# A change to a kernel

A Trainium2 kernel in Tile. Each change is traced through the code before it is run; then its result is given, and at the end why.

## The inputs

From the reference program:

~~~python
D_MODEL = 2048
BATCH = 1
SEQ = 256
DEPTH = 2
DEC_BATCH = 8
DEC_SEQ = 1
PAST_LEN = 2048
PAGE_SIZE = 128
N_MIXERS = 2
N_CONV_LAYERS = (DEPTH + 1) // N_MIXERS
N_HGRN_LAYERS = DEPTH // N_MIXERS
D_CONV = D_MODEL
CONV_WIDTH = 31
HGRN_EXPAND = 128
HGRN_HEADS = D_MODEL // HGRN_EXPAND
HGRN_DK = HGRN_EXPAND
HGRN_DV = D_MODEL // HGRN_HEADS
CHUNK = 64
D_FF = 5632
FFN_WIDTH = 3
EPS = 1e-6
kernel_name = "hybrid_conformer_hgrn2_convffn_step"
_drawn_inputs = setup_inputs
def setup_inputs(seed: int = 0) -> dict:
    key = jax.random.key(seed)
    ks = jax.random.split(key, 32)
    def nrm(k, shape, scale):
        return jax.random.normal(k, shape, dtype=jnp.float32) * scale
    D = D_MODEL
    return {
        'x_prompt': nrm(ks[0], (BATCH, SEQ, D), 1.0),
        'x_sample': nrm(ks[1], (DEC_BATCH, DEC_SEQ, D), 1.0),
        'state_conv': nrm(ks[2], (N_CONV_LAYERS, DEC_BATCH, CONV_WIDTH - 1, D_CONV), 0.5),
        'state_hgrn': nrm(ks[3], (N_HGRN_LAYERS, DEC_BATCH, HGRN_HEADS, HGRN_DK, HGRN_DV), 0.3),
        'state_ffn': nrm(ks[4], (DEPTH, DEC_BATCH, FFN_WIDTH - 1, 2 * D_FF), 1.0),
        'norm_mix': 1.0 + nrm(ks[5], (DEPTH, D), 0.02),
        'norm_ffn': 1.0 + nrm(ks[6], (DEPTH, D), 0.02),
        'norm_final': 1.0 + nrm(ks[7], (D,), 0.02),
        'conv_w_pw1': nrm(ks[8], (N_CONV_LAYERS, D, 2 * D_CONV), D ** -0.5),
        'conv_b_pw1': nrm(ks[9], (N_CONV_LAYERS, 2 * D_CONV), 0.02),
        'conv_w_dw': nrm(ks[10], (N_CONV_LAYERS, CONV_WIDTH, D_CONV), CONV_WIDTH ** -0.5),
        'conv_b_dw': nrm(ks[11], (N_CONV_LAYERS, D_CONV), 0.02),
        'conv_ln_g': 1.0 + nrm(ks[12], (N_CONV_LAYERS, D_CONV), 0.02),
        'conv_ln_b': nrm(ks[13], (N_CONV_LAYERS, D_CONV), 0.02),
        'conv_w_pw2': nrm(ks[14], (N_CONV_LAYERS, D_CONV, D), D_CONV ** -0.5),
        'conv_b_pw2': nrm(ks[15], (N_CONV_LAYERS, D), 0.02),
        'hgrn_w_q': nrm(ks[16], (N_HGRN_LAYERS, D, HGRN_HEADS * HGRN_DK), D ** -0.5),
        'hgrn_w_f': nrm(ks[17], (N_HGRN_LAYERS, D, HGRN_HEADS * HGRN_DK), D ** -0.5),
        'hgrn_w_i': nrm(ks[18], (N_HGRN_LAYERS, D, HGRN_HEADS * HGRN_DV), D ** -0.5),
        'hgrn_w_g': nrm(ks[19], (N_HGRN_LAYERS, D, D), D ** -0.5),
        'hgrn_w_o': nrm(ks[20], (N_HGRN_LAYERS, D, D), D ** -0.5),
        'hgrn_lb_raw': nrm(ks[21], (N_HGRN_LAYERS, HGRN_HEADS * HGRN_DK), 1.0),
        'hgrn_norm_g': 1.0 + nrm(ks[22], (N_HGRN_LAYERS, D), 0.02),
        'ffn_w_up': nrm(ks[23], (DEPTH, D, 2 * D_FF), D ** -0.5),
        'ffn_w_dw': nrm(ks[24], (DEPTH, FFN_WIDTH, 2 * D_FF), FFN_WIDTH ** -0.5),
        'ffn_b_dw': nrm(ks[25], (DEPTH, 2 * D_FF), 0.02),
        'ffn_w_down': nrm(ks[26], (DEPTH, D_FF, D), D_FF ** -0.5),
    }
def setup_inputs(seed=0):
    import zlib
    import numpy as np
    out = dict(_drawn_inputs(seed))
    spreads = {}
    factors = {'norm_final': 7.904,
     'conv_ln_g': 3.535,
     'conv_ln_b': 3.67,
     'hgrn_norm_g': 22.235,
     'ffn_b_dw': 2.981,
     'norm_ffn': 2.761,
     'conv_b_pw2': 4.614}
    for name, (base, spread) in spreads.items():
        noise = np.random.default_rng([zlib.crc32(name.encode()), seed]).standard_normal(out[name].shape)
        drawn = base * np.exp(spread * noise) if base else spread * noise
        out[name] = __import__('jax').numpy.asarray(drawn.astype(out[name].dtype))
    for name, factor in factors.items():
        out[name] = (out[name] * factor).astype(out[name].dtype)
    return out
~~~

## The kernel

This version passes the check below. Parts that the changes do not touch are left out, as marked.

~~~python
from contextlib import ExitStack
import concourse.bass as bass
import concourse.tile as tile
from concourse import mybir
from concourse._compat import with_exitstack
F32 = mybir.dt.float32
F32R = mybir.dt.float32r
I32 = mybir.dt.int32
AF = mybir.ActivationFunctionType
ALU = mybir.AluOpType
AX = mybir.AxisListType
PSUM = bass.MemoryType.PSUM
DRAM = bass.MemoryType.DRAM
P = 128
D = 2048
KT = D // P
SEQ = 256
NB = 8
T = SEQ + NB
CW = 31
HEADS = 16
DFF = 5632
FT = DFF // P
CHUNKS = 4
FC = FT // CHUNKS
EPS = 1e-6
LV = [0, 1, 2, 4, 8, 16, 32]
_FIELDS = [
# ... lines 29 to 32 left out
COL, NPAR = {}, 0
# ... lines 34 to 36 left out
NATIVE = {("pw1", n) for n in range(2 * KT)} | {("pw2", 0), ("pw2", 1)}
AHEAD = 2
LOADS = 4
GATE_AFTER = (3, 4, 6, 7, 9, 10, 12, 13, 15)
# ... lines 41 to 48 left out
def kernel_body(ctx: ExitStack, tc: tile.TileContext, a: dict):
    nc = tc.nc
    vec, act, pe = nc.vector, nc.scalar, nc.tensor
    ctx.enter_context(tc.manual_schedule(engines={mybir.EngineType.PE, mybir.EngineType.Activation, mybir.EngineType.DVE}))
    cp = ctx.enter_context(tc.tile_pool(name="cp", bufs=1))
    sp = ctx.enter_context(tc.tile_pool(name="sp", bufs=1))
    wp = ctx.enter_context(tc.tile_pool(name="wp", bufs=3))
    ps = ctx.enter_context(tc.tile_pool(name="ps", bufs=5, space=PSUM))
    def bank(name):
        return ps.tile([P, 512], F32, tag="pt", name=name)
    xall = cp.tile([P, KT, T], F32, tag="x", name="x")
    x = [xall[:, k, :] for k in range(KT)]
    par = cp.tile([P, NPAR], F32, tag="par", name="par")
    cst = cp.tile([P, P + len(LV) * 64], F32, tag="cst", name="cst")
    ones = cp.tile([P, P], F32, tag="ones", name="ones")
# ... lines 64 to 66 left out
    ident = cst[:, :P]
    def pcol(name, i):
        c = COL[name] + i
        return par[:, c : c + 1]
# ... lines 71 to 74 left out
    def ffn_order(layer):
        ups = [[(f"up{layer}", j) for f in range(c * FC, c * FC + FC) for j in (f, FT + f)] for c in range(CHUNKS)]
        dns = [[(f"dn{layer}", c * KT + n) for n in range(KT)] for c in range(CHUNKS)]
        seq = ups[0]
        for c in range(1, CHUNKS):
            seq = seq + ups[c] + dns[c - 1]
        return seq + dns[-1]
# ... lines 82 to 86 left out
    cnt = dict(load=0, hi=0, lo=0, use=0)
    def depth(key):
        return FC if key[0].startswith("dn") else KT
    def load(between=None):
        if cnt["load"] < len(order):
            key = order[cnt["load"]]
            w = wp.tile([P, KT, P], F32, tag="w", name=f"w_{key[0]}_{key[1]}")
# ... lines 94 to 102 left out
    def split_hi():
        if cnt["hi"] < len(order):
            key = order[cnt["hi"]]
            cnt["hi"] += 1
            if key in NATIVE:
                parts[key] = (raw.pop(key), None)
                return
            kk = depth(key)
            wh = wp.tile([P, KT, P], F32R, tag="wh", name=f"wh_{key[0]}_{key[1]}")
            act.copy(wh[:, :kk, :], raw[key][:, :kk, :])
            parts[key] = (wh, None)
    def split_lo():
        if cnt["lo"] < len(order):
            key = order[cnt["lo"]]
            cnt["lo"] += 1
            if key in NATIVE:
                return
            kk = depth(key)
            wl = wp.tile([P, KT, P], F32R, tag="wl", name=f"wl_{key[0]}_{key[1]}")
            wh = parts[key][0]
            vec.tensor_tensor(out=wl[:, :kk, :], in0=raw.pop(key)[:, :kk, :], in1=wh.bitcast(F32)[:, :kk, :], op=ALU.subtract)
            parts[key] = (wh, wl)
    def upto(what, fn, i):
        while cnt[what] < min(i, len(order)):
            fn()
    todo = [([], [], []) for _ in range(12)]
    def later(slots, fn, last=False, first=False):
        todo[slots][0 if first else 2 if last else 1].append(fn)
    def turn():
        todo.append(([], [], []))
        return todo.pop(0)
    def flush():
        for _ in range(len(todo)):
            for fns in turn():
                for fn in fns:
                    fn()
    def step(pt, ww, k, last, rhs, full):
        wh, wl = ww
        if wl is None:
            pe.matmul(pt[:, :T], wh[:, k, :], full[k], start=(k == 0), stop=last)
            return
        rh, rl = rhs[k]
        pe.matmul(pt[:, :T], wh[:, k, :], rh, start=(k == 0), stop=False)
        pe.matmul(pt[:, :T], wh[:, k, :], rl, start=False, stop=False)
        pe.matmul(pt[:, :T], wl[:, k, :], rh, start=False, stop=last)
    def slot(keys, rhs, full=None, ahead=AHEAD):
# ... lines 149 to 151 left out
        for key in keys:
# ... lines 153 to 168 left out
        return [pt for pt, _ in pts]
    def rsqrt(y, v, t):
        yi = y.bitcast(I32)
        vec.tensor_scalar(out=yi, in0=v.bitcast(I32), scalar1=1, scalar2=None, op0=ALU.arith_shift_right)
        vec.tensor_scalar(out=yi, in0=yi, scalar1=-1.0, scalar2=float(0x5F3759DF), op0=ALU.mult, op1=ALU.add)
        for _ in range(3):
            vec.tensor_tensor(out=t, in0=v, in1=y, op=ALU.mult)
            vec.scalar_tensor_tensor(out=t, in0=t, scalar=-0.5, in1=y, op0=ALU.mult, op1=ALU.mult)
            vec.scalar_tensor_tensor(out=y, in0=t, scalar=1.5, in1=y, op0=ALU.add, op1=ALU.mult)
    class Stats:
        def __init__(self, name):
            self.name, self.n = name, 0
            self.y = sp.tile([P, T], F32, tag="rstd", name=f"rstd_{name}", bufs=2)
        def square(self, src):
            sq = sp.tile([P, T], F32, tag="sq", name=f"sq_{self.name}_{self.n}", bufs=3)
            act.activation(sq, src, AF.Square)
            return sq
        def add(self, sq):
            if self.n == 0:
                self.acc = sp.tile([P, T], F32, tag="acc", name=f"acc_{self.name}")
                self.first = sq
            else:
                vec.tensor_tensor(out=self.acc, in0=self.first if self.n == 1 else self.acc, in1=sq, op=ALU.add)
            self.n += 1
        def finish(self, pt=None):
            if pt is None:
                pt = ps.tile([P, 512], F32, tag="st", name=f"st_{self.name}", bufs=1)
                pe.matmul(pt[:, :T], ones, self.acc, start=True, stop=True)
            v = sp.tile([P, T], F32, tag="nv", name=f"nv_{self.name}")
            t = sp.tile([P, T], F32, tag="nt", name=f"nt_{self.name}")
            vec.tensor_scalar(out=v, in0=pt[:, :T], scalar1=1.0 / D, scalar2=EPS, op0=ALU.mult, op1=ALU.add)
            rsqrt(self.y, v, t)
    def high(k, src, name, scale=None, h=None):
        if h is None:
            h = sp.tile([P, T], F32R, tag=f"h{k}", name=f"h_{name}_{k}")
        if scale is None:
            act.copy(h, src)
        else:
            act.activation(h, src, AF.Identity, scale=scale)
        return h
    def low(k, src, h, name, scale=None, lo=None):
        if lo is None:
            lo = sp.tile([P, T], F32R, tag=f"l{k}", name=f"l_{name}_{k}")
        if scale is None:
            vec.tensor_tensor(out=lo, in0=src, in1=h.bitcast(F32), op=ALU.subtract)
        else:
            vec.scalar_tensor_tensor(out=lo, in0=src, scalar=scale, in1=h.bitcast(F32), op0=ALU.mult, op1=ALU.subtract)
        return h, lo
    def residual(n, pt, st, hl, name, scale, bias=None):
        hold = {}
        def add():
            if bias is None:
                vec.tensor_tensor(out=x[n], in0=x[n], in1=pt[:, :T], op=ALU.add)
            else:
                vec.scalar_tensor_tensor(out=x[n], in0=pt[:, :T], scalar=bias, in1=x[n], op0=ALU.add, op1=ALU.add)
            if st is not None:
                hold["sq"] = st.square(x[n])
            if hl is not None:
                hl.append(high(n, x[n], name, scale(n)))
        def rest():
            if hl is not None:
                hl[n] = low(n, x[n], hl[n], name, scale(n))
            if st is not None:
                st.add(hold["sq"])
        later(0, add)
        later(0, rest, last=True)
    lb = cp.tile([P, KT], F32, tag="lb", name="lb")
    lbc = cp.tile([P, KT], F32, tag="lbc", name="lbc")
    def lower_bounds():
        r = par[:, COL["lb_raw"] : COL["lb_raw"] + KT].unsqueeze(2)
        e = cp.tile([P, KT, 1], F32, tag="e", name="e")
        vec.tensor_reduce(out=lb, in_=r, axis=AX.X, op=ALU.max)
        vec.tensor_tensor(out=e, in0=r, in1=lb.unsqueeze(2), op=ALU.subtract)
        act.activation(e, e, AF.Exp)
        vec.tensor_reduce(out=lb, in_=e, axis=AX.X, op=ALU.add)
        vec.reciprocal(lb, lb)
        vec.tensor_tensor(out=e, in0=e, in1=lb.unsqueeze(2), op=ALU.mult)
        vec.tensor_tensor(out=lb, in0=e[:, :, 0], in1=e[:, :, 0], op=ALU.subtract)
        vec.tensor_scalar(out=lbc, in0=lb, scalar1=-1.0, scalar2=1.0, op0=ALU.mult, op1=ALU.add)
    with ExitStack() as ph:
        gp = ph.enter_context(tc.tile_pool(name="gp", bufs=1))
        cstate = gp.tile([P, KT, CW - 1, NB], F32, tag="cstate", name="cstate")
# ... lines 251 to 258 left out
        for k in range(KT):
            sq = st.square(x[k])
            t = sp.tile([P, T], F32, tag=f"h{k}", name=f"xr{k}")
# ... lines 262 to 264 left out
        csum = gp.tile([P, KT, NB], F32, tag="csum", name="csum")
        ulast = gp.tile([P, KT, CW - 1 + NB], F32, tag="ulast", name="ulast")
        wall = par[:, COL["w_dw"] : COL["w_dw"] + KT * CW].rearrange("p (k j) -> p k j", j=CW)
        def conv_state():
            vec.tensor_tensor(out=cstate, in0=cstate, in1=wall[:, :, : CW - 1].unsqueeze(3).to_broadcast((P, KT, CW - 1, NB)),
                              op=ALU.mult)
            vec.tensor_reduce(out=csum, in_=cstate.rearrange("p k j b -> p k b j"), axis=AX.X, op=ALU.add)
        NM = 4
        c, m = [], {}
        def square(i):
            sq = m["sq", i] = sp.tile([P, T], F32, tag="sq", name=f"sq_ln_{i}", bufs=3)
            act.activation(sq, c[i], AF.Square)
        def summed(i):
            sq = m.pop(("sq", i))
            if i == 0:
                m["d"] = gp.tile([P, T], F32, tag="dsum", name="dsum")
                m["q"] = gp.tile([P, T], F32, tag="qsum", name="qsum")
                vec.tensor_copy(m["d"], c[i])
                vec.tensor_copy(m["q"], sq)
            else:
                vec.tensor_tensor(out=m["d"], in0=m["d"], in1=c[i], op=ALU.add)
                vec.tensor_tensor(out=m["q"], in0=m["q"], in1=sq, op=ALU.add)
        def sigmoid(i, pg):
            sg = m["sg", i] = gp.tile([P, T], F32, tag="sg", name=f"sg{i}", bufs=2)
            if i == 0:
                vec.tensor_tensor(out=sg, in0=pg[:, :T], in1=st.y, op=ALU.mult)
                pg = sg
            act.activation(sg, pg[:, :T], AF.Sigmoid, bias=pcol("b_pw1", KT + i))
        def glu(i, pa):
            sg = m.pop(("sg", i))
            u = gp.tile([P, T], F32, tag="u", name=f"u{i}", bufs=3)
            if i == 0:
                vec.tensor_tensor(out=u, in0=pa[:, :T], in1=st.y, op=ALU.mult)
                pa = u
            vec.scalar_tensor_tensor(out=u, in0=pa[:, :T], scalar=pcol("b_pw1", i), in1=sg, op0=ALU.add, op1=ALU.mult)
            m[i] = u
            ci = gp.tile([P, T], F32, tag=f"c{i}", name=f"c{i}")
            c.append(ci)
            act.activation(ci, u, AF.Identity, scale=pcol("w_dw", i * CW + CW - 1), bias=pcol("b_dw", i))
            act.copy(ulast[:, i, :], u[:, SEQ - CW + 1 :])
        def taps(i, lo, hi):
            u, ci = m[i], c[i]
            if hi == CW - 1:
                part = m["part", i] = gp.tile([P, T], F32, tag="part", name=f"part{i}", bufs=2)
# ... lines 309 to 329 left out
        def gathered(i):
            ci = c[i]
            if i == 1:
                m["s"] = sp.tile([P, T], F32, tag="acc", name="s0")
                vec.tensor_tensor(out=m["s"], in0=c[0], in1=c[1], op=ALU.add)
            elif 1 < i < NM:
                vec.tensor_tensor(out=m["s"], in0=m["s"], in1=ci, op=ALU.add)
            if i == NM - 1:
                later(0, centre, last=True)
            if i > NM:
                summed(i)
        def centre():
            pm = ps.tile([P, 512], F32, tag="st", name="pm0", bufs=1)
            pe.matmul(pm[:, :T], ones, m["s"], start=True, stop=True)
            m["m0"] = gp.tile([P, T], F32, tag="m0", name="m0")
            act.mul(m["m0"], pm[:, :T], 1.0 / (NM * P))
        def catch_up():
            for j in range(NM + 1):
                vec.tensor_tensor(out=c[j], in0=c[j], in1=m["m0"], op=ALU.subtract)
                square(j)
                if j > 0:
                    summed(j - 1)
            summed(NM)
        xg = []
        def normalise():
            st.finish()
            for k in range(KT):
                g = gp.tile([P, T], F32, tag=f"xg{k}", name=f"xg{k}")
                vec.tensor_tensor(out=g, in0=xr[k], in1=st.y, op=ALU.mult)
                xg.append(g)
        later(0, normalise, last=True)
        later(2, conv_state, last=True)
# ... lines 362 to 380 left out
        mu = gp.tile([P, T], F32, tag="mu", name="mu")
        var = sp.tile([P, T], F32, tag="nv", name="var")
        tmp = sp.tile([P, T], F32, tag="nt", name="tmp")
        rl = sp.tile([P, T], F32, tag="rstd", name="rstd_ln", bufs=2)
        p1 = ps.tile([P, 512], F32, tag="st", name="p_mu", bufs=1)
# ... lines 386 to 389 left out
        vec.tensor_tensor(out=tmp, in0=mu, in1=mu, op=ALU.mult)
        vec.tensor_scalar(out=var, in0=p2[:, :T], scalar1=1.0 / D, scalar2=EPS, op0=ALU.mult, op1=ALU.add)
        vec.tensor_tensor(out=var, in0=var, in1=tmp, op=ALU.subtract)
        rsqrt(rl, var, tmp)
        hl = []
        lows = gp.tile([P, KT, T], F32R, tag="cstate", name="lows")
        for i in range(KT):
# ... lines 397 to 399 left out
            hl.append(high(i, c[i], "ln", h=gp.tile([P, T], F32R, tag=f"xg{i}", name=f"h_ln_{i}")))
        def lowers():
            upto("lo", split_lo, cnt["use"] + 1)
            for i in range(KT):
                hl[i] = low(i, c[i], hl[i], "ln", lo=lows[:, i, :])
# ... lines 405 to 414 left out
    def conv_ffn(layer, hl, rs, scale):
        rstd = rs.y
        with ExitStack() as ph:
            fp = ph.enter_context(tc.tile_pool(name="fp", bufs=2))
            f1 = ph.enter_context(tc.tile_pool(name="f1", bufs=1))
            old = [f1.tile([P, 2 * FT, NB], F32, tag=f"old{r}", name=f"old{layer}_{r}") for r in range(2)]
            pre = f1.tile([P, 2 * FT, NB], F32, tag="pre", name=f"pre{layer}")
            new = f1.tile([P, 2 * FT, 2 + NB], F32, tag="new", name=f"new{layer}")
# ... lines 423 to 427 left out
            def state():
                vec.tensor_tensor(out=pre, in0=old[0], in1=wv[:, :, 0:1].to_broadcast((P, 2 * FT, NB)), op=ALU.mult)
                vec.tensor_tensor(out=old[0], in0=old[1], in1=wv[:, :, 1:2].to_broadcast((P, 2 * FT, NB)), op=ALU.mult)
                vec.tensor_tensor(out=pre, in0=pre, in1=old[0], op=ALU.add)
            later(0, rs.finish, last=True)
            later(0, state, last=True)
            def half(j, which):
                pt, = slot([(f"up{layer}", j)], hl)
                h = fp.tile([P, T], F32, tag="h" + which, name=f"H{layer}_{j}")
                cc = fp.tile([P, T], F32, tag="c" + which, name=f"C{layer}_{j}")
                def evac():
                    vec.tensor_tensor(out=h, in0=pt[:, :T], in1=rstd, op=ALU.mult)
                    act.activation(cc, h, AF.Identity, scale=wv[:, j, 2:3], bias=pcol("ffn_b", layer * 2 * FT + j))
                    act.copy(new[:, j, :], h[:, SEQ - 2 :])
                def conv():
                    for d in (1, 2):
                        vec.scalar_tensor_tensor(out=cc[:, d:SEQ], in0=h[:, : SEQ - d], scalar=wv[:, j, 2 - d : 3 - d],
                                                 in1=cc[:, d:SEQ], op0=ALU.mult, op1=ALU.add)
                    vec.tensor_tensor(out=cc[:, SEQ:], in0=cc[:, SEQ:], in1=pre[:, j, :], op=ALU.add)
# ... lines 447 to 449 left out
            def up(f):
                gh = fp.tile([P, T], F32R, tag="gh", name=f"gh{layer}_{f}", bufs=2 * FC)
                gl = fp.tile([P, T], F32R, tag="gl", name=f"gl{layer}_{f}", bufs=2 * FC)
                cg = half(f, "g")
                later(1, lambda: act.activation(cg, cg, AF.Silu))
                cu = half(FT + f, "u")
                def gate():
                    vec.tensor_tensor(out=cu, in0=cg, in1=cu, op=ALU.mult)
                    act.copy(gh, cu)
                later(1, gate)
                later(1, lambda: vec.tensor_tensor(out=gl, in0=cu, in1=gh.bitcast(F32), op=ALU.subtract), last=True)
                return gh, gl
            st = Stats(f"after{layer}")
            nxt = None if scale is None else []
            def down(ch, g):
                end = ch == CHUNKS - 1
                for n in range(KT):
                    pt, = slot([(f"dn{layer}", ch * KT + n)], g)
                    residual(n, pt, st if end else None, nxt if end else None, f"after{layer}", scale)
# ... lines 469 to 480 left out
    with ExitStack() as ph:
        hp = ph.enter_context(tc.tile_pool(name="hp", bufs=2))
        h1 = ph.enter_context(tc.tile_pool(name="h1", bufs=1))
        dp = ph.enter_context(tc.tile_pool(name="dp", bufs=2, space=DRAM))
        rstd = st.y
        later(0, st.finish, last=True)
        mask = cst[:, P:].rearrange("p (o n) -> p o n", o=1).to_broadcast((P, 2, len(LV) * 64))
        AT = [h1.tile([P, 2, P], F32, tag=f"AT{i}", name=f"AT{i}") for i in range(2)]
        for t in AT:
            vec.memset(t[64:, :, :64], 0.0)
        gss = h1.tile([P, HEADS, NB], F32, tag="gss", name="gss")
        o2 = h1.tile([P, HEADS, T], F32, tag="o2", name="o2")
        heads = [dict() for _ in range(HEADS)]
        def normal(pt, tag, name):
            z = hp.tile([P, T], F32, tag=tag, name=name)
            vec.tensor_tensor(out=z, in0=pt[:, :T], in1=rstd, op=ALU.mult)
            return z
        def forget(h, pt):
            d = heads[h]
            d["sm"] = hp.tile([P, NB, P], F32, tag="sm", name=f"sm{h}")
            nc.sync.dma_start(d["sm"], a["hs"][h].rearrange("p (b v) -> p b v", b=NB))
            z = normal(pt, "z", f"zf{h}")
            f = d["f"] = hp.tile([P, T], F32, tag="f", name=f"f{h}")
            k = d["k"] = hp.tile([P, T], F32, tag="k", name=f"k{h}")
            act.activation(f, z, AF.Sigmoid)
            act.activation(k, z, AF.Sigmoid, scale=-1.0)
            act.activation(f, f, AF.Identity, scale=lbc[:, h : h + 1], bias=lb[:, h : h + 1])
            act.activation(k, k, AF.Identity, scale=lbc[:, h : h + 1])
        def query(h, pt):
            d = heads[h]
            z = normal(pt, "z", f"zq{h}")
            q = d["q"] = hp.tile([P, T], F32, tag="q", name=f"q{h}")
            act.activation(q, z, AF.Sigmoid)
            vec.tensor_tensor(out=q, in0=z, in1=q, op=ALU.mult)
        def doubling(h, lo, hi):
            d = heads[h]
            if lo == 1:
                f, q = d["f"], d["q"]
                d["K"], d["Q"], d["F"] = {0: d["k"], 1: d["k"]}, {0: q}, {1: f[:, :SEQ]}
                d["Q"][1] = h1.tile([P, SEQ], F32, tag="Q1", name=f"Q1_{h}")
                vec.tensor_tensor(out=d["Q"][1], in0=q[:, :SEQ], in1=f[:, :SEQ], op=ALU.mult)
            K, Q, F = d["K"], d["Q"], d["F"]
            b = lo
            while b < hi:
                nb = SEQ // (2 * b)
                Fv = F[b].rearrange("p (n s) -> p n s", s=2)
                if 2 * b < SEQ:
                    F[2 * b] = h1.tile([P, nb], F32, tag=f"F{2 * b}", name=f"F{2 * b}_{h}")
                    vec.tensor_tensor(out=F[2 * b], in0=Fv[:, :, 0], in1=Fv[:, :, 1], op=ALU.mult)
                K[2 * b] = h1.tile([P, SEQ], F32, tag=f"K{2 * b}", name=f"K{2 * b}_{h}")
                old, new = (t.rearrange("p (n s m) -> p n s m", s=2, m=b) for t in (K[b][:, :SEQ], K[2 * b]))
                vec.tensor_tensor(out=new[:, :, 0, :], in0=old[:, :, 0, :], in1=Fv[:, :, 1:2].to_broadcast((P, nb, b)), op=ALU.mult)
                act.copy(new[:, :, 1, :], old[:, :, 1, :])
                if 2 * b < SEQ:
                    Q[2 * b] = h1.tile([P, SEQ], F32, tag=f"Q{2 * b}", name=f"Q{2 * b}_{h}")
                    old, new = (t.rearrange("p (n s m) -> p n s m", s=2, m=b) for t in (Q[b], Q[2 * b]))
                    vec.tensor_tensor(out=new[:, :, 1, :], in0=old[:, :, 1, :], in1=Fv[:, :, 0:1].to_broadcast((P, nb, b)), op=ALU.mult)
                    act.copy(new[:, :, 0, :], old[:, :, 0, :])
                b *= 2
        def value(h, pt):
            d = heads[h]
            d["v"] = normal(pt, "v", f"v{h}")
        def flip(h):
            d = heads[h]
            v = d["v"]
            pv = d["pv"] = bank(f"pv{h}")
            for i in range(2):
                pe.transpose(pv[:, i * P : (i + 1) * P], v[:, i * P : (i + 1) * P], ident)
            pe.transpose(pv[:NB, 2 * P : 3 * P], v[:, SEQ:], ident)
        def rows(h):
            d = heads[h]
            pv = d.pop("pv")
            vs = hp.tile([NB, P], F32, tag="vs", name=f"vs{h}", bufs=1)
            act.copy(vs, pv[:NB, 2 * P : 3 * P])
            V = d["V"] = hp.tile([P, 2, P], F32, tag="V", name=f"V{h}")
            act.copy(V, pv[:, : 2 * P].rearrange("p (i v) -> p i v", i=2))
            vd = dp.tile([NB, P], F32, tag="vd", name=f"vd{h}")
            nc.sync.dma_start(vd, vs)
            vb = d["vb"] = hp.tile([P, NB, P], F32, tag="vb", name=f"vb{h}", bufs=1)
            nc.sync.dma_start(vb, vd.rearrange("b v -> (b v)").partition_broadcast(P).rearrange("p (b v) -> p b v", b=NB))
        def scores(h):
            d = heads[h]
            K, Q = d["K"], d["Q"]
            pl = d["pl"] = ps.tile([P, 2, 512], F32, tag="pl", name=f"pl{h}", bufs=1)
            for l, b in enumerate(LV):
                for hf in range(2):
                    for i in range(2):
                        s = (2 * hf + i) * 64
                        pe.matmul(pl[i * 64 : i * 64 + 64, hf, l * 64 : (l + 1) * 64], K[b][:, s : s + 64], Q[b][:, s : s + 64],
                                  start=True, stop=True)
            pa = d["pa"] = bank(f"pa{h}")
            pe.matmul(pa[:, :P], K[128][:, :P], Q[128][:, P:SEQ], start=True, stop=True)
            for hf in range(2):
                s = hf * P
                pe.matmul(pa[:64, P + hf * 64 : P + (hf + 1) * 64], K[64][:, s : s + 64], Q[64][:, s + 64 : s + P], start=True, stop=True)
            for i in range(2):
                pe.transpose(pa[:, (2 + i) * P : (3 + i) * P], K[256][:, i * P : (i + 1) * P], ident)
        def select(h):
            d = heads[h]
            pa, pl, W = d.pop("pa"), d.pop("pl"), AT[h % 2]
            Kt = d["Kt"] = hp.tile([P, 2, P], F32, tag="Kt", name=f"Kt{h}", bufs=1)
            act.copy(Kt, pa[:, 2 * P :].rearrange("p (i k) -> p i k", i=2))
            act.copy(W[:64, :, 64:], pa[:64, P : 2 * P].rearrange("p (o t) -> p o t", o=2))
            A1 = d["A1"] = hp.tile([P, P], F32, tag="A1", name=f"A1_{h}", bufs=1)
            act.copy(A1, pa[:, :P])
            vec.tensor_tensor(out=pl[:, :, : len(LV) * 64], in0=pl[:, :, : len(LV) * 64], in1=mask, op=ALU.mult)
            lm = pl[:, :, : len(LV) * 64].rearrange("p o (l t) -> p o t l", t=64)
            for i in range(2):
                r = slice(i * 64, i * 64 + 64)
                vec.tensor_reduce(out=W[r, :, r], in_=lm[r], axis=AX.X, op=ALU.add)
        def sample_state(h):
            d = heads[h]
            f, k, sm, vb = d["f"], d["k"], d["sm"], d["vb"]
            for b in range(NB):
                act.activation(sm[:, b, :], sm[:, b, :], AF.Identity, scale=f[:, SEQ + b : SEQ + b + 1])
            for b in range(NB):
                vec.scalar_tensor_tensor(out=sm[:, b, :], in0=vb[:, b, :], scalar=k[:, SEQ + b : SEQ + b + 1], in1=sm[:, b, :],
                                         op0=ALU.mult, op1=ALU.add)
            nc.sync.dma_start(a["o_hs"][h].rearrange("p (b v) -> p b v", b=NB), sm)
        def outputs(h):
            d = heads[h]
            Kt, V, A1, W = d["Kt"], d["V"], d["A1"], AT[h % 2]
            po = d["po"] = bank(f"po{h}")
            pe.matmul(po[:, 2 * P : 3 * P], Kt[:, 0, :], V[:, 0, :], start=True, stop=False)
            pe.matmul(po[:, 2 * P : 3 * P], Kt[:, 1, :], V[:, 1, :], start=False, stop=True)
            pe.matmul(po[:, P : 2 * P], A1, V[:, 0, :], start=True, stop=False)
            pe.matmul(po[:, P : 2 * P], W[:, 1, :], V[:, 1, :], start=False, stop=True)
            pe.matmul(po[:, :P], W[:, 0, :], V[:, 0, :], start=True, stop=True)
            q, sm, pos = d["q"], d["sm"], m["pos"]
            for b in range(NB):
                pe.matmul(pos[:, h * NB + b : h * NB + b + 1], sm[:, b, :], q[:, SEQ + b : SEQ + b + 1], start=True, stop=True)
        def head_norm(h):
            d = heads[h]
            po = d.pop("po")
            junk = hp.tile([P, P], F32, tag="junk", name=f"junk{h}", bufs=1)
            ss = hp.tile([P, 2], F32, tag="ss", name=f"ss{h}")
            tt = hp.tile([P, 2], F32, tag="tt", name=f"tt{h}")
            rr = hp.tile([P, 2], F32, tag="rr", name=f"rr{h}")
            for i in range(2):
                act.activation(junk, po[:, i * P : (i + 1) * P], AF.Square, accum_out=ss[:, i : i + 1])
            So = hp.tile([P, P], F32, tag="So", name=f"So{h}")
            act.copy(So, po[:, 2 * P : 3 * P])
            nc.sync.dma_start(a["o_hp"][h], So)
            vec.tensor_scalar(out=ss, in0=ss, scalar1=1.0 / P, scalar2=EPS, op0=ALU.mult, op1=ALU.add)
            rsqrt(rr, ss, tt)
            on = d["on"] = hp.tile([P, 2, P], F32, tag="on", name=f"on{h}")
            for i in range(2):
                act.activation(on[:, i, :], po[:, i * P : (i + 1) * P], AF.Identity, scale=rr[:, i : i + 1])
        def flop(h):
            d = heads[h]
            on = d["on"]
            pt = d["pot"] = bank(f"pot{h}")
            for i in range(2):
                pe.transpose(pt[:, i * P : (i + 1) * P], on[:, i, :], ident)
        def columns(h):
            act.copy(o2[:, h, :SEQ], heads[h].pop("pot")[:, :SEQ])
            heads[h]["done"] = True
        def gates(h, pt):
            z = heads[h]["zg"] = normal(pt, "z", f"zg{h}")
            s = heads[h]["gs"] = hp.tile([P, T], F32, tag="gsig", name=f"gsig{h}", bufs=2)
            act.activation(s, z, AF.Sigmoid)
        def gated(h):
            assert heads[h]["done"]
            z, s = heads[h]["zg"], heads[h]["gs"]
            vec.scalar_tensor_tensor(out=s, in0=z, scalar=pcol("hgrn_g", h), in1=s, op0=ALU.mult, op1=ALU.mult)
            vec.tensor_copy(gss[:, h, :], s[:, SEQ:])
            vec.tensor_tensor(out=o2[:, h, :SEQ], in0=o2[:, h, :SEQ], in1=s[:, :SEQ], op=ALU.mult)
        n = HEADS * NB
        def sample_norm():
            two = hp.tile([P, 2, n], F32, tag="on", name="sample_two")
            sq, v = two[:, 0, :], two[:, 1, :]
            r = hp.tile([P, n], F32, tag="junk", name="sample_r", bufs=1)
            act.activation(sq, m["pos"][:, :n], AF.Square)
            pt = bank("p_so")
            pe.matmul(pt[:, :n], ones, sq, start=True, stop=True)
            vec.tensor_scalar(out=v, in0=pt[:, :n], scalar1=1.0 / P, scalar2=EPS, op0=ALU.mult, op1=ALU.add)
            rsqrt(r, v, sq)
            vec.tensor_tensor(out=o2[:, :, SEQ:], in0=m["pos"][:, :n].rearrange("p (h b) -> p h b", b=NB),
                              in1=r.rearrange("p (h b) -> p h b", b=NB), op=ALU.mult)
        ohl = []
        def parted(lo, hi):
            if lo == 0:
                his = [f"{t}{2 << i}" for i in range(7) for t in "KQ"] + ["K256", "Q1"]
                m["his"] = [h1.tile([P, T], F32R, tag=t, name=f"h_o_{t}") for t in his]
                los = [hp.tile([P, T], F32R, tag=t, name=f"l_o_{t}_{i}") for t in ("f", "k", "q", "v") for i in range(2)]
                for i, t in enumerate(("sm", "sm", "vb")):
                    t3 = hp.tile([P, 3, T], F32R, tag=t, name=f"l_o_{t}_{i}", bufs=1 if t == "vb" else 2)
                    los += [t3[:, j, :] for j in range(3)]
                m["los"] = los
            vec.tensor_tensor(out=o2[:, lo:hi, SEQ:], in0=o2[:, lo:hi, SEQ:], in1=gss[:, lo:hi, :], op=ALU.mult)
            for h in range(lo, hi):
                ohl.append(high(h, o2[:, h, :], "o", h=m["his"][h]))
            for h in range(lo, hi):
                ohl[h] = low(h, o2[:, h, :], ohl[h], "o", lo=m["los"][h])
        for name, h in HGRN:
            pt, = slot([(name, h)], hl)
            if (name, h) == ("hf", 0):
                m["pos"] = ps.tile([P, 512], F32, tag="st", name="pos", bufs=1)
            if name == "hf":
                later(0, lambda h=h, pt=pt: forget(h, pt))
            elif name == "hq":
                later(0, lambda h=h, pt=pt: query(h, pt))
                later(0, lambda h=h: doubling(h, 1, 8), last=True)
            elif name == "hi":
                later(0, lambda h=h, pt=pt: value(h, pt))
                later(0, lambda h=h: doubling(h, 8, SEQ), last=True)
                later(1, lambda h=h: flip(h), last=True)
                later(1, lambda h=h: scores(h), last=True)
                later(2, lambda h=h: rows(h), first=True)
                later(2, lambda h=h: select(h), last=True)
                later(3, lambda h=h: sample_state(h), last=True)
                later(4, lambda h=h: outputs(h), last=True)
                later(5, lambda h=h: head_norm(h))
                if h == HEADS - 1:
                    later(5, sample_norm, last=True)
                later(6, lambda h=h: flop(h), last=True)
                later(7, lambda h=h: columns(h), first=True)
            else:
                later(0, lambda h=h, pt=pt: gates(h, pt))
                later(0, lambda h=h: gated(h), last=True)
                if h == HEADS - 2:
                    later(0, lambda: parted(0, HEADS - 1), last=True)
# ... lines 703 to 713 left out
    _, st = conv_ffn(1, hl, st, None)
    st.finish()
    for k in range(KT):
        vec.scalar_tensor_tensor(out=x[k], in0=x[k], scalar=pcol("norm_final", k), in1=st.y, op0=ALU.mult, op1=ALU.mult)
        if k % 4 == 3:
            nc.sync.dma_start(a["o_y"][:, k - 3 : k + 1, :], xall[:, k - 3 : k + 1, :])
_OUT_SHAPES = {
# ... lines 721 to 731 left out
    def tiles(w):
        k, n = w.shape
        return np.ascontiguousarray(w.reshape(k // P, P, n // P, P).transpose(2, 1, 0, 3)).reshape(n // P, P, k)
    def chans(v):
        v = v.reshape(-1, P)
        return v.T
# ... lines 738 to 770 left out
    new = r["o_conv_new"].transpose(2, 1, 0).reshape(CW - 1 + NB, D)
# ... lines 772 to 785 left out
def kernel(**inputs):
    import concourse.bacc as _bacc
    from concourse.bass_utils import run_bass_kernel_spmd as _run
    nc = _bacc.Bacc("TRN2", target_bir_lowering=False, num_devices=1)
    arrays = {f"in_{n}": v for n, v in _layout(inputs).items()}
    aps = {n[3:]: nc.dram_tensor(n, v.shape, mybir.dt.from_np(v.dtype), kind="ExternalInput").ap() for n, v in arrays.items()}
    for n, shape in _OUT_SHAPES.items():
        aps[n] = nc.dram_tensor(n, shape, F32, kind="ExternalOutput").ap()
    with tile.TileContext(nc) as tc:
        kernel_body(tc, aps)
    r = _run(nc, [arrays], core_ids=[0])
    return _unpack(r.results[0])
~~~

## The check

Each version is built for the chip and then run in the instruction-level simulator with its race detector on. The run must end, and the outputs must be finite and agree with the reference within bounds. A version can fail by a data race, a semaphore race, a deadlock, NaN or inf, wrong values, a read of memory that it has not written, or a refusal by the build. The simulator fills memory that was never written with NaN and refuses most reads of bytes that still belong to an earlier tile. Tile gives a tile its slot at its first write; tiles of one tag take their slots in the order in which the code first writes them, while other ready work may be reordered; a deadlock over slots is found when the kernel is built. The race detector takes semaphore waits and drains, with what follows from them, as order. Queue order serves between TensorE's matmuls and transposes, except in the row-tile case below; on another engine it does not order a compute instruction's write after an earlier compute instruction's read, whatever the distance. It also counts as data races, when nothing orders them, two engines on one PSUM bank and 32-partition quadrant, reads included; two matmuls from different row tiles of one tiling mode into one bank and quadrant; and two Pool instructions in which different Q7 cores both read or both write the same 16 partitions, the cores being counted from each operand's start partition. A wait on an engine's compute instruction covers its earlier compute instructions. Most reads of SBUF or PSUM bytes last written under another tensor's name are refused, padding included.

## Change 1, to the kernel above

~~~diff
--- before.py
+++ after.py
@@ -490,6 +490,14 @@
             vec.memset(t[64:, :, :64], 0.0)
         gss = h1.tile([P, HEADS, NB], F32, tag="gss", name="gss")
         o2 = h1.tile([P, HEADS, T], F32, tag="o2", name="o2")
+        G = {}
+        for i in range(8):
+            g = G[1 << i] = h1.tile([P, 2, P >> i, 2], F32, tag=f"G{1 << i}", name=f"G{1 << i}")
+            vec.memset(g, 1.0)
+        def gated_by(b):
+            at = G[b][:, 0, 0, 1:]
+            n = SEQ // (2 * b)
+            return bass.AP(at.tensor, at.offset, [at.ap[0], [2, n], [2 * n - 1, 2]])
         heads = [dict() for _ in range(HEADS)]
         def normal(pt, tag, name):
             z = hp.tile([P, T], F32, tag=tag, name=name)
@@ -500,42 +508,43 @@
             d["sm"] = hp.tile([P, NB, P], F32, tag="sm", name=f"sm{h}")
             nc.sync.dma_start(d["sm"], a["hs"][h].rearrange("p (b v) -> p b v", b=NB))
             z = normal(pt, "z", f"zf{h}")
-            f = d["f"] = hp.tile([P, T], F32, tag="f", name=f"f{h}")
-            k = d["k"] = hp.tile([P, T], F32, tag="k", name=f"k{h}")
-            act.activation(f, z, AF.Sigmoid)
+            d["qk"] = hp.tile([P, 3, T], F32, tag="qk", name=f"qk{h}")
+            k = d["qk"][:, 2, :]
+            fs = d["fs"] = hp.tile([P, NB], F32, tag="fs", name=f"fs{h}")
             act.activation(k, z, AF.Sigmoid, scale=-1.0)
-            act.activation(f, f, AF.Identity, scale=lbc[:, h : h + 1], bias=lb[:, h : h + 1])
+            act.activation(z, z, AF.Sigmoid)
             act.activation(k, k, AF.Identity, scale=lbc[:, h : h + 1])
+            act.activation(gated_by(1), z[:, :SEQ].rearrange("p (n s) -> p n s", s=2), AF.Identity,
+                           scale=lbc[:, h : h + 1], bias=lb[:, h : h + 1])
+            act.activation(fs, z[:, SEQ:], AF.Identity, scale=lbc[:, h : h + 1], bias=lb[:, h : h + 1])
         def query(h, pt):
             d = heads[h]
-            z = normal(pt, "z", f"zq{h}")
-            q = d["q"] = hp.tile([P, T], F32, tag="q", name=f"q{h}")
-            act.activation(q, z, AF.Sigmoid)
-            vec.tensor_tensor(out=q, in0=z, in1=q, op=ALU.mult)
+            z = d["zq"] = normal(pt, "z", f"zq{h}")
+            act.activation(d["qk"][:, 0, :], z, AF.Sigmoid)
         def doubling(h, lo, hi):
             d = heads[h]
             if lo == 1:
-                f, q = d["f"], d["q"]
-                d["K"], d["Q"], d["F"] = {0: d["k"], 1: d["k"]}, {0: q}, {1: f[:, :SEQ]}
-                d["Q"][1] = h1.tile([P, SEQ], F32, tag="Q1", name=f"Q1_{h}")
-                vec.tensor_tensor(out=d["Q"][1], in0=q[:, :SEQ], in1=f[:, :SEQ], op=ALU.mult)
-            K, Q, F = d["K"], d["Q"], d["F"]
+                qk = d["qk"]
+                q = qk[:, 0, :]
+                vec.tensor_tensor(out=q, in0=d.pop("zq"), in1=q, op=ALU.mult)
+                two = lambda t: t[:, :SEQ].rearrange("p (n s) -> p n s", s=2)
+                vec.tensor_tensor(out=two(qk[:, 1, :]), in0=two(q), in1=gated_by(1), op=ALU.mult)
+                d["R"] = {1: qk[:, 1:3, :]}
+            R = d["R"]
             b = lo
             while b < hi:
-                nb = SEQ // (2 * b)
-                Fv = F[b].rearrange("p (n s) -> p n s", s=2)
+                n = SEQ // (2 * b)
+                g = G[b]
                 if 2 * b < SEQ:
-                    F[2 * b] = h1.tile([P, nb], F32, tag=f"F{2 * b}", name=f"F{2 * b}_{h}")
-                    vec.tensor_tensor(out=F[2 * b], in0=Fv[:, :, 0], in1=Fv[:, :, 1], op=ALU.mult)
-                K[2 * b] = h1.tile([P, SEQ], F32, tag=f"K{2 * b}", name=f"K{2 * b}_{h}")
-                old, new = (t.rearrange("p (n s m) -> p n s m", s=2, m=b) for t in (K[b][:, :SEQ], K[2 * b]))
-                vec.tensor_tensor(out=new[:, :, 0, :], in0=old[:, :, 0, :], in1=Fv[:, :, 1:2].to_broadcast((P, nb, b)), op=ALU.mult)
-                act.copy(new[:, :, 1, :], old[:, :, 1, :])
-                if 2 * b < SEQ:
-                    Q[2 * b] = h1.tile([P, SEQ], F32, tag=f"Q{2 * b}", name=f"Q{2 * b}_{h}")
-                    old, new = (t.rearrange("p (n s m) -> p n s m", s=2, m=b) for t in (Q[b], Q[2 * b]))
-                    vec.tensor_tensor(out=new[:, :, 1, :], in0=old[:, :, 1, :], in1=Fv[:, :, 0:1].to_broadcast((P, nb, b)), op=ALU.mult)
-                    act.copy(new[:, :, 0, :], old[:, :, 0, :])
+                    vec.tensor_tensor(out=gated_by(2 * b), in0=g[:, 0, :, 1].rearrange("p (n s) -> p n s", s=2),
+                                      in1=g[:, 1, :, 0].rearrange("p (n s) -> p n s", s=2), op=ALU.mult)
+                    R[2 * b] = h1.tile([P, 2, T], F32, tag=f"R{2 * b}", name=f"R{2 * b}_{h}")
+                    old, new = (t[:, :, :SEQ].rearrange("p r (n m) -> p r n m", m=b) for t in (R[b], R[2 * b]))
+                    vec.tensor_tensor(out=new, in0=old, op=ALU.mult,
+                                      in1=g.rearrange("p r n s -> p r (n s)").unsqueeze(3).to_broadcast((P, 2, 2 * n, b)))
+                else:
+                    K = d["K"] = h1.tile([P, P], F32, tag="K", name=f"K_{h}")
+                    vec.tensor_scalar(out=K, in0=R[b][:, 1, :b], scalar1=g[:, 1, 0, 0:1], scalar2=None, op0=ALU.mult)
                 b *= 2
         def value(h, pt):
             d = heads[h]
@@ -552,7 +561,7 @@
             pv = d.pop("pv")
             vs = hp.tile([NB, P], F32, tag="vs", name=f"vs{h}", bufs=1)
             act.copy(vs, pv[:NB, 2 * P : 3 * P])
-            V = d["V"] = hp.tile([P, 2, P], F32, tag="V", name=f"V{h}")
+            V = d["V"] = hp.tile([P, 2, P], F32, tag="V", name=f"V{h}", bufs=1)
             act.copy(V, pv[:, : 2 * P].rearrange("p (i v) -> p i v", i=2))
             vd = dp.tile([NB, P], F32, tag="vd", name=f"vd{h}")
             nc.sync.dma_start(vd, vs)
@@ -560,21 +569,23 @@
             nc.sync.dma_start(vb, vd.rearrange("b v -> (b v)").partition_broadcast(P).rearrange("p (b v) -> p b v", b=NB))
         def scores(h):
             d = heads[h]
-            K, Q = d["K"], d["Q"]
+            R, qk, K = d["R"], d["qk"], d["K"]
             pl = d["pl"] = ps.tile([P, 2, 512], F32, tag="pl", name=f"pl{h}", bufs=1)
             for l, b in enumerate(LV):
                 for hf in range(2):
                     for i in range(2):
                         s = (2 * hf + i) * 64
-                        pe.matmul(pl[i * 64 : i * 64 + 64, hf, l * 64 : (l + 1) * 64], K[b][:, s : s + 64], Q[b][:, s : s + 64],
+                        key, query = (qk[:, 2, :], qk[:, 0, :]) if b == 0 else (R[b][:, 1, :], R[b][:, 0, :])
+                        pe.matmul(pl[i * 64 : i * 64 + 64, hf, l * 64 : (l + 1) * 64], key[:, s : s + 64], query[:, s : s + 64],
                                   start=True, stop=True)
             pa = d["pa"] = bank(f"pa{h}")
-            pe.matmul(pa[:, :P], K[128][:, :P], Q[128][:, P:SEQ], start=True, stop=True)
+            pe.matmul(pa[:, :P], R[128][:, 1, :P], R[128][:, 0, P:SEQ], start=True, stop=True)
             for hf in range(2):
                 s = hf * P
-                pe.matmul(pa[:64, P + hf * 64 : P + (hf + 1) * 64], K[64][:, s : s + 64], Q[64][:, s + 64 : s + P], start=True, stop=True)
-            for i in range(2):
-                pe.transpose(pa[:, (2 + i) * P : (3 + i) * P], K[256][:, i * P : (i + 1) * P], ident)
+                pe.matmul(pa[:64, P + hf * 64 : P + (hf + 1) * 64], R[64][:, 1, s : s + 64], R[64][:, 0, s + 64 : s + P],
+                          start=True, stop=True)
+            for i, k in enumerate((K, R[128][:, 1, P:SEQ])):
+                pe.transpose(pa[:, (2 + i) * P : (3 + i) * P], k, ident)
         def select(h):
             d = heads[h]
             pa, pl, W = d.pop("pa"), d.pop("pl"), AT[h % 2]
@@ -588,11 +599,14 @@
             for i in range(2):
                 r = slice(i * 64, i * 64 + 64)
                 vec.tensor_reduce(out=W[r, :, r], in_=lm[r], axis=AX.X, op=ALU.add)
+        def decay(h):
+            d = heads[h]
+            fs, sm = d["fs"], d["sm"]
+            for b in range(NB):
+                act.activation(sm[:, b, :], sm[:, b, :], AF.Identity, scale=fs[:, b : b + 1])
         def sample_state(h):
             d = heads[h]
-            f, k, sm, vb = d["f"], d["k"], d["sm"], d["vb"]
-            for b in range(NB):
-                act.activation(sm[:, b, :], sm[:, b, :], AF.Identity, scale=f[:, SEQ + b : SEQ + b + 1])
+            k, sm, vb = d["qk"][:, 2, :], d["sm"], d["vb"]
             for b in range(NB):
                 vec.scalar_tensor_tensor(out=sm[:, b, :], in0=vb[:, b, :], scalar=k[:, SEQ + b : SEQ + b + 1], in1=sm[:, b, :],
                                          op0=ALU.mult, op1=ALU.add)
@@ -606,24 +620,32 @@
             pe.matmul(po[:, P : 2 * P], A1, V[:, 0, :], start=True, stop=False)
             pe.matmul(po[:, P : 2 * P], W[:, 1, :], V[:, 1, :], start=False, stop=True)
             pe.matmul(po[:, :P], W[:, 0, :], V[:, 0, :], start=True, stop=True)
-            q, sm, pos = d["q"], d["sm"], m["pos"]
+        def sample_outputs(h):
+            d = heads[h]
+            q, sm, pos = d["qk"][:, 0, :], d["sm"], m["pos"]
             for b in range(NB):
                 pe.matmul(pos[:, h * NB + b : h * NB + b + 1], sm[:, b, :], q[:, SEQ + b : SEQ + b + 1], start=True, stop=True)
-        def head_norm(h):
-            d = heads[h]
-            po = d.pop("po")
+        def squares(h):
+            d = heads[h]
+            po = d["po"]
             junk = hp.tile([P, P], F32, tag="junk", name=f"junk{h}", bufs=1)
-            ss = hp.tile([P, 2], F32, tag="ss", name=f"ss{h}")
-            tt = hp.tile([P, 2], F32, tag="tt", name=f"tt{h}")
-            rr = hp.tile([P, 2], F32, tag="rr", name=f"rr{h}")
+            ss = d["ss"] = hp.tile([P, 2], F32, tag="ss", name=f"ss{h}")
             for i in range(2):
                 act.activation(junk, po[:, i * P : (i + 1) * P], AF.Square, accum_out=ss[:, i : i + 1])
             So = hp.tile([P, P], F32, tag="So", name=f"So{h}")
             act.copy(So, po[:, 2 * P : 3 * P])
             nc.sync.dma_start(a["o_hp"][h], So)
+        def head_norm(h):
+            d = heads[h]
+            ss = d["ss"]
+            tt = hp.tile([P, 2], F32, tag="tt", name=f"tt{h}")
+            d["rr"] = hp.tile([P, 2], F32, tag="rr", name=f"rr{h}")
             vec.tensor_scalar(out=ss, in0=ss, scalar1=1.0 / P, scalar2=EPS, op0=ALU.mult, op1=ALU.add)
-            rsqrt(rr, ss, tt)
-            on = d["on"] = hp.tile([P, 2, P], F32, tag="on", name=f"on{h}")
+            rsqrt(d["rr"], ss, tt)
+        def normed(h):
+            d = heads[h]
+            po, rr = d.pop("po"), d["rr"]
+            on = d["on"] = hp.tile([P, 2, P], F32, tag="on", name=f"on{h}", bufs=1)
             for i in range(2):
                 act.activation(on[:, i, :], po[:, i * P : (i + 1) * P], AF.Identity, scale=rr[:, i : i + 1])
         def flop(h):
@@ -647,7 +669,7 @@
             vec.tensor_tensor(out=o2[:, h, :SEQ], in0=o2[:, h, :SEQ], in1=s[:, :SEQ], op=ALU.mult)
         n = HEADS * NB
         def sample_norm():
-            two = hp.tile([P, 2, n], F32, tag="on", name="sample_two")
+            two = hp.tile([P, 2, n], F32, tag="on", name="sample_two", bufs=1)
             sq, v = two[:, 0, :], two[:, 1, :]
             r = hp.tile([P, n], F32, tag="junk", name="sample_r", bufs=1)
             act.activation(sq, m["pos"][:, :n], AF.Square)
@@ -660,13 +682,15 @@
         ohl = []
         def parted(lo, hi):
             if lo == 0:
-                his = [f"{t}{2 << i}" for i in range(7) for t in "KQ"] + ["K256", "Q1"]
-                m["his"] = [h1.tile([P, T], F32R, tag=t, name=f"h_o_{t}") for t in his]
-                los = [hp.tile([P, T], F32R, tag=t, name=f"l_o_{t}_{i}") for t in ("f", "k", "q", "v") for i in range(2)]
-                for i, t in enumerate(("sm", "sm", "vb")):
-                    t3 = hp.tile([P, 3, T], F32R, tag=t, name=f"l_o_{t}_{i}", bufs=1 if t == "vb" else 2)
-                    los += [t3[:, j, :] for j in range(3)]
-                m["los"] = los
+                m["his"], m["los"] = [], [h1.tile([P, T], F32R, tag="G1", name="l_o_G")]
+                for i in range(1, 8):
+                    t = h1.tile([P, 2, T], F32R, tag=f"R{1 << i}", name=f"h_o_{i}")
+                    m["his"] += [t[:, j, :] for j in range(2)]
+                m["his"] += [hp.tile([P, T], F32R, tag="v", name=f"h_o_v{i}") for i in range(2)]
+                for t, n in ("qk", 2), ("sm", 2), ("vb", 1):
+                    for i in range(n):
+                        t3 = hp.tile([P, 3, T], F32R, tag=t, name=f"l_o_{t}{i}", bufs=n)
+                        m["los"] += [t3[:, j, :] for j in range(3)]
             vec.tensor_tensor(out=o2[:, lo:hi, SEQ:], in0=o2[:, lo:hi, SEQ:], in1=gss[:, lo:hi, :], op=ALU.mult)
             for h in range(lo, hi):
                 ohl.append(high(h, o2[:, h, :], "o", h=m["his"][h]))
@@ -677,24 +701,28 @@
             if (name, h) == ("hf", 0):
                 m["pos"] = ps.tile([P, 512], F32, tag="st", name="pos", bufs=1)
             if name == "hf":
-                later(0, lambda h=h, pt=pt: forget(h, pt))
+                later(0, lambda h=h, pt=pt: forget(h, pt), first=True)
             elif name == "hq":
-                later(0, lambda h=h, pt=pt: query(h, pt))
+                later(0, lambda h=h, pt=pt: query(h, pt), first=True)
                 later(0, lambda h=h: doubling(h, 1, 8), last=True)
             elif name == "hi":
-                later(0, lambda h=h, pt=pt: value(h, pt))
+                later(0, lambda h=h, pt=pt: value(h, pt), first=True)
                 later(0, lambda h=h: doubling(h, 8, SEQ), last=True)
                 later(1, lambda h=h: flip(h), last=True)
                 later(1, lambda h=h: scores(h), last=True)
                 later(2, lambda h=h: rows(h), first=True)
-                later(2, lambda h=h: select(h), last=True)
-                later(3, lambda h=h: sample_state(h), last=True)
-                later(4, lambda h=h: outputs(h), last=True)
-                later(5, lambda h=h: head_norm(h))
+                later(2, lambda h=h: select(h))
+                later(2, lambda h=h: decay(h), last=True)
+                later(3, lambda h=h: outputs(h), last=True)
+                later(3, lambda h=h: sample_state(h))
+                later(3, lambda h=h: sample_outputs(h), last=True)
+                later(4, lambda h=h: squares(h), first=True)
+                later(4, lambda h=h: head_norm(h), last=True)
                 if h == HEADS - 1:
                     later(5, sample_norm, last=True)
-                later(6, lambda h=h: flop(h), last=True)
-                later(7, lambda h=h: columns(h), first=True)
+                later(5, lambda h=h: normed(h), first=True)
+                later(5, lambda h=h: flop(h), last=True)
+                later(6, lambda h=h: columns(h), first=True)
             else:
                 later(0, lambda h=h, pt=pt: gates(h, pt))
                 later(0, lambda h=h: gated(h), last=True)
~~~

### Trace

1. Hunks in diff order.
- Setup: new h1 tiles `G1`…`G128`, memset to 1.0, and a hand-built view `gated_by(b)`.
- `forget`/`query`/`doubling`: tags f, k, q, K*, Q*, F* become `qk` [P,3,T], `fs`, `R2`…`R128` [P,2,T], `K` [P,P] and the G tiles.
- `rows`: `V` goes to bufs=1.
- `scores`: operands are re-indexed to R, qk and K.
- `decay` is split from `sample_state`, and `sample_outputs` from `outputs`.
- `head_norm` is split into `squares`, `head_norm` and `normed`; tag `on` goes to bufs=1.
- `sample_norm`: `two` (tag `on`) is given bufs=1.
- `parted`: the reused tags change.
- The `later` offsets change.

2. Does `gated_by` address the right elements? `G[b]` has 2 rows of 2n floats, with n = 128/b. The view starts at element 1 and has steps [2,n],[2n-1,2]. With s=0 it gives 1+2j, which is `G[0,j,1]`. With s=1 it gives 2n+2j, which is `G[1,j,0]`. For b=1, j=127 the elements are 255 and 510, inside 512. For b=128, n=1, they are 1 and 2 of 4. The partition step is the tile's own `at.ap[0]`, and later steps stay inside the row. The untouched elements stay 1.0 from the memset, so every read of `g` finds written bytes.

3. Is the recurrence the same? At b=1, `R[1]` is qk rows 1 and 2: q·f and k. `R[2b] = R[b]·g` multiplies Q's odd blocks by `G[0,j,1]` (the even F) and K's even blocks by `G[1,j,0]` (the odd F), and the rest by 1. That equals the removed multiplies and copies. The next gate is `g[:,0,:,1]·g[:,1,:,0]`, which is F[b] even times odd, written through `gated_by(2b)` with shapes [P,n/2,2] on both sides. In a middle trip, b=8, n=16: in0 is [P,2,32,8] and in1 is [P,2,32] broadcast to 8. In the last trip, b=128: K = R[128] K-row, first half, times `g[:,1,0,0:1]`, the odd F. The second half of the old K[256] was a plain copy, and `R[128][:, 1, P:SEQ]` is transposed directly. The values agree. Three free dims on `tensor_tensor` are also used by `conv_state`.

4. Can the single-buffered G tiles be overwritten too early? G[1] is rewritten by `forget(h+1)`, in code after `doubling(h, 1, 8)` read it. G[8] is rewritten by `doubling(h+1, 1, 8)`, which runs after `doubling(h, 8, SEQ)`. The order in code is read, then write, and Tile tracks the tile's accesses, so waits follow. The view keeps `at.tensor`, the same tile.

5. Space in bytes per partition, for the changed tags. Old: 16 K/Q tags at 1056 (the size T in `parted`) = 16896; F tags 1056; f, k, q 6336; V 2048; on 2048; total 28384. New: G 4096; R 7·2112 = 14784; K 512; qk 6336; fs 64; V 1024; on 1024; total 27840. That is 544 less, so it still fits.

6. Does `parted` still give 16 tiles each? `his` has 7·2 + 2 = 16. `los` has 1 + 6 + 6 + 3 = 16. The bufs agree with the tags' other uses: qk 2, sm 2, vb 1, v 2. The last readers of R, qk and sm for head 15 sit at offsets 1 to 3 after its `hi`, no later than before. The HGRN order is left out, so the distance to gate 14 cannot be counted, but it did not shrink.

7. `V` at bufs=1: `rows(h)` writes at offset 2 and `outputs(h)` reads at offset 3. The next head's `rows` comes at least three slots later if a head takes hf, hq, hi. The code order is therefore read of V_h, then write of V_{h+1}, on that reading.

8. `on` at bufs=1, ordinary heads: `normed(h)` runs at offset 5 in the first list, `flop(h)` at offset 5 in the last list. The next head's `normed` is a later turn, so `on` is released by then in program order.

9. `on` at bufs=1, head 15. Which order holds between `sample_norm` and `flop(15)`? Both are registered while `(hi, 15)` is handled:
`later(5, sample_norm, last=True)`
`later(5, lambda h=h: normed(h), first=True)`
`later(5, lambda h=h: flop(h), last=True)`
`later` appends to list 2 for `last=True`, so todo[5] list 2 holds `sample_norm` and then `flop(15)`; list 0 holds `normed(15)`. `flush` runs lists 0, 1, 2 in order; `slot`'s own turn handling is left out, but both calls lie in one list. Code order in that turn: `normed(15)`, `sample_norm`, `flop(15)`.

10. Follow the slot. `normed(15)` writes `on15` into the only slot of tag `on`. `sample_norm` creates `sample_two` under the same tag with bufs=1; its first write is `act.activation(sq, m["pos"][:, :n], AF.Square)`. That write needs the slot free, which needs every accessor of `on15` finished. The last accessors are the transposes in `flop(15)`: `pe.transpose(pt[...], on[:, i, :], ident)`. On the PE, the instruction that `sample_norm` adds ahead of them is `pe.matmul(pt[:, :n], ones, sq, ...)`, which reads `sq`.

11. Is there an escape? The kernel enters `tc.manual_schedule` with PE, Activation and DVE listed, which names PE and ACT as scheduled by the code's order. In that order the ACT Square waits for `flop(15)`'s transposes, those transposes stand behind the matmul on PE, and the matmul waits for the Square. That is a cycle of three. Before the change, `on` had two slots and `flop` stood at offset 6: `sample_two` took the slot of head 14, whose `flop` was already issued, while `on15` held the other. The second slot is gone. Only a scheduler that moves the transposes ahead of the matmul would break the cycle, and the manual order speaks against it.

12. Remaining places. `junk` at bufs=1: `squares(15)` writes it at offset 4 and `sample_r` takes it at offset 5, with its accessors past in code order. `decay` scales `sm` at offset 2, before `sample_state` at 3 adds to it and `sample_outputs` reads it. `po` lives from offset 3 to 5, one bank of five; how many others are held at once depends partly on `slot`. `ss` is written by `squares` and read by `head_norm` under the same name. Nothing here fails ahead of step 11.

13. Weighing: the arithmetic, the views, the space and the tile counts close. The slot cycle on tag `on` at the last head is certain under the code's order on PE and ACT, and such a cycle is found when the kernel is built, before any value is computed. The forecast is a deadlock over the single `on` slot between `sample_norm` and `flop(15)`.

Verdict before the run: it deadlocks (chance of passing: 6 in 100).

### Result

The version deadlocked.

~~~text
DeadlockException: Deadlock detected!
Tile sample_two_17253 (needed by I-17255, InstActivation from kernel.py::675) is waiting for a slot of tag 'on' of pool 'hp' (bufs=1); all of that tag's slots are held by on15_17242.
Tile w_ho_3_17460 (needed by I-17461, InstDMACopy from kernel.py::96) is waiting for a slot of tag 'w' of pool 'wp' (bufs=3); all of that tag's slots are held by w_ho_0_17192, w_ho_1_17278, w_ho_2_17341.
If the tiles on a line above must be live at the same time, raise bufs= for their tag or give some of them another tag.
  line 822, in kernel: with tile.TileContext(nc) as tc:
~~~

## Trying a fix

Step 11 found this fault. The message's `sample_two_17253`, needed by activation I-17255 at line 675, is that step's Square; `on15_17242` holds the single slot of `on`. The line on `w_ho_3_17460` is likely the queue behind it. The repair places `flop(15)` before `sample_norm`.

~~~diff
--- before.py
+++ after.py
@@ -719,8 +719,8 @@
                 later(4, lambda h=h: squares(h), first=True)
                 later(4, lambda h=h: head_norm(h), last=True)
+                later(5, lambda h=h: normed(h), first=True)
+                later(5, lambda h=h: flop(h), last=True)
                 if h == HEADS - 1:
                     later(5, sample_norm, last=True)
-                later(5, lambda h=h: normed(h), first=True)
-                later(5, lambda h=h: flop(h), last=True)
                 later(6, lambda h=h: columns(h), first=True)
             else:
~~~

List 2 now runs `flop(15)` before `sample_norm`, so the transposes that release `on15` precede the `p_so` matmul on the PE and wait only for `normed(15)`. No tile grows, and `sample_norm` stays in its turn, ahead of what is registered later. The new risk is that `pot15` is already live when `p_so` takes a bank; `po15`, `pv15` and `pa15` are finished, so five banks should suffice. A fault hidden in `parted`'s reused tags or in the left-out code remains possible. Chance of passing: 87 in 100.

The patched version passed the check.

The run confirms that the new registration order breaks the cycle and that the banks sufficed; the patched version was not run on a chip. It cures the fault. "wait only for `normed(15)`" is too narrow: the transposes also need a free bank for `pot15`. The patch gives up only having the sample norm issued ahead of head 15's transposes. By the printed lines, offset 4, before `on15` is written, is another place, but that was not run.

## Why change 1 failed

The rule that decides the case is the one the message states: a tile waits for a slot of its tag until a holder is released. Under `tc.manual_schedule` the instructions of PE and Activation stay in code order, so the holder's last reader must not stand, in the queue of its own engine, behind an instruction that waits for the new tile; nor may anything that this reader needs. Before the change, two slots let `sample_two` take head 14's, whose transposes came earlier.

On a chip. The build stops while the instructions are being ordered, so no program exists and nothing reaches a chip.

The trace in hindsight. Steps 9 to 11 decided it and hold: registration order, the single slot, then the cycle through PE and ACT. Recounted: old tags 28384 bytes, new 27840, a drop of 544; both `his` and `los` hold 16. Steps 6 and 7 leaned on the omitted HGRN order, and step 12 on the unseen `slot` for the banks; the patched version, which keeps all those lines, settles them for the check. Step 11's doubt whether a scheduler might reorder is settled by the deadlock.

To carry over. When a change cuts the slots of a tag or moves a holder's last reader, list every other tile of that tag and check, over the turns and in the registration order within one turn, that neither the last reader of the holder whose slot is needed nor anything that it needs is queued on its engine behind an instruction that waits for the new tile.
